# A change to a kernel

A Trainium2 kernel in Tile. Each change is traced through the code before it is run; then its result is given, and at the end why.

## The inputs

From the reference program:

~~~python
D_MODEL = 1024
BATCH = 1
SEQ = 512
DEPTH = 1
CHUNK = 128
RET_HEADS = 4
RET_DK = 128
RET_DV = 256
RET_QK_W = RET_HEADS * RET_DK
RET_V_W = RET_HEADS * RET_DV
SGU_GROUPS = 4
SGU_W = 1024
SGU_GW = SGU_W // SGU_GROUPS
D_FF = 2816
CONV_W = 3
ROPE_BASE = 10000.0
EPS = 1e-6
IN_SPLITS = (RET_QK_W, RET_QK_W, RET_V_W, RET_V_W, SGU_W, SGU_W, D_MODEL, D_MODEL)
IN_W = sum(IN_SPLITS)
kernel_name = "hybrid_retention_sgu_convffn_block"
_drawn_inputs = setup_inputs
def setup_inputs(seed: int = 0) -> dict:
    key = jax.random.key(seed)
    ks = jax.random.split(key, 20)
    f32 = jnp.float32
    nrm = lambda k, shape, s: jax.random.normal(k, shape, f32) * s
    gamma0 = 1.0 - 2.0 ** (-5.0 - np.arange(RET_HEADS, dtype=np.float32))
    logit0 = jnp.asarray(np.log(gamma0) - np.log1p(-gamma0), f32)
    return {
        "x": nrm(ks[0], (BATCH, SEQ, D_MODEL), 1.0),
        "g_pre_mix": 1.0 + nrm(ks[1], (D_MODEL,), 0.05),
        "w_in": nrm(ks[2], (D_MODEL, IN_W), D_MODEL ** -0.5),
        "ret_decay_logit": logit0[None, :] + nrm(ks[3], (2, RET_HEADS), 0.1),
        "sgu_ln_g": 1.0 + nrm(ks[4], (SGU_W,), 0.05),
        "sgu_ln_b": nrm(ks[5], (SGU_W,), 0.02),
        "w_spatial": nrm(ks[6], (SGU_GROUPS, CHUNK, CHUNK), CHUNK ** -0.5),
        "b_spatial": nrm(ks[7], (SGU_GROUPS, CHUNK), 0.02),
        "w_ret_o": nrm(ks[8], (RET_V_W, D_MODEL), RET_V_W ** -0.5),
        "w_sgu_o": nrm(ks[9], (SGU_W, D_MODEL), SGU_W ** -0.5),
        "w_out": nrm(ks[10], (D_MODEL, D_MODEL), D_MODEL ** -0.5),
        "g_post_mix": 1.0 + nrm(ks[11], (D_MODEL,), 0.05),
        "g_pre_ffn": 1.0 + nrm(ks[12], (D_MODEL,), 0.05),
        "w_up": nrm(ks[13], (D_MODEL, 2 * D_FF), D_MODEL ** -0.5),
        "conv_w": nrm(ks[14], (CONV_W, 2 * D_FF), CONV_W ** -0.5),
        "conv_b": nrm(ks[15], (2 * D_FF,), 0.02),
        "w_down": nrm(ks[16], (D_FF, D_MODEL), D_FF ** -0.5),
        "g_post_ffn": 1.0 + nrm(ks[17], (D_MODEL,), 0.05),
    }
def setup_inputs(seed=0):
    import zlib
    import numpy as np
    out = dict(_drawn_inputs(seed))
    spreads = {}
    factors = {'sgu_ln_b': 4.193, 'b_spatial': 4.633, 'conv_b': 3.396}
    for name, (base, spread) in spreads.items():
        noise = np.random.default_rng([zlib.crc32(name.encode()), seed]).standard_normal(out[name].shape)
        drawn = base * np.exp(spread * noise) if base else spread * noise
        out[name] = __import__('jax').numpy.asarray(drawn.astype(out[name].dtype))
    for name, factor in factors.items():
        out[name] = (out[name] * factor).astype(out[name].dtype)
    return out
~~~

## The kernel

This version passes the check below. Parts that the changes do not touch are left out, as marked.

~~~python
from contextlib import ExitStack
import numpy as np
import concourse.bass as bass
import concourse.tile as tile
from concourse import mybir
from concourse.masks import make_identity
from concourse._compat import with_exitstack
F32 = mybir.dt.float32
F32R = mybir.dt.float32r
AF = mybir.ActivationFunctionType
ALU = mybir.AluOpType
P = 128
D = 1024
S = 512
NT = S // P
KD = D // P
DFF = 2816
NF = DFF // P
H = 4
DK = 128
DV = 256
EPS = 1e-6
NW = 146
SV0, U0, GATE0, GATE1 = 24, 32, 40, 72
UW = 4
LOOK = 4
NBLK = 66
WARM = 17
RES_OUT = 6
DOWN0 = NW - NF
DP = 9
WHOLE = NF - 2 * DP
EAGER = 8
UP0 = DOWN0 - 2 * NF
EARLY = 4
QK = (4, 0, 5, 1, 6, 2, 7, 3)
COUPLES = [(i, i + 1) for i in range(4, 22, 2)]
PRE, FFNG, LNG, LNB = 0, 8, 16, 24
CW, CB = 32, 32 + 3 * 2 * NF
DEC = CB + 2 * NF
NPAR = DEC + 8
@with_exitstack
def tile_block(ctx: ExitStack, tc, xT, x, wall, par, cs, wsp, bsp, gpost, gffn, out):
    nc = tc.nc
    sb = ctx.enter_context(tc.tile_pool(name="sb", bufs=1))
    pp = ctx.enter_context(tc.tile_pool(name="pp", bufs=8, space=bass.MemoryType.PSUM))
    dp_ = ctx.enter_context(tc.tile_pool(name="dp", bufs=1, space=bass.MemoryType.DRAM))
    uid = [0]
    def nm(s):
        uid[0] += 1
        return f"{s}_{uid[0]}"
    def blk(dt=F32, n="blk", shape=(P, S)):
        return sb.tile(list(shape), dt, tag="blk", bufs=NBLK, name=nm(n))
    pads = {"hi192": 16, "lo64": 32}
    def pad(n):
        if n in pads:
            const("pad_" + n, [P, pads.pop(n)])
    def hi192(n, dt=F32R):
        pad("hi192")
        return sb.tile([P, S], dt, tag="hi192", bufs=5, name=nm(n))
    def lo64(n, dt=F32R):
        pad("lo64")
        return sb.tile([P, S], dt, tag="lo64", bufs=5, name=nm(n))
    def tmp(n="tmp", shape=(P, S)):
        return sb.tile(list(shape), F32, tag="tmp", bufs=6, name=nm(n))
    def halves(n):
        return [blk(n=n), blk(n=n)]
    def small(n, w, bufs=2):
        return sb.tile([P, w], F32, tag=n, bufs=bufs, name=nm(n))
    def ps(shape=(P, S)):
        return pp.tile(list(shape), F32, tag="ps", name=nm("ps"))
    def const(n, shape):
        return sb.tile(list(shape), F32, tag=n, bufs=1, name=n)
    def copy(o, i):
        return nc.scalar.activation(out=o, in_=i, func=AF.Copy)
    def two(t):
        return t.rearrange("p (n c) -> p n c", n=2)
    def turns(t, f=None):
        v_ = t.rearrange("p (n c) -> p c n", n=2)
        return v_ if f is None else v_[:, f, :]
    def in_turn(o):
        return o.rearrange("p (c n) -> p n c", n=2)
    def as32(t):
        return t.bitcast(F32)
    low = [None]
    def split(hi, lo, src):
        copy(hi, src)
        low[0] = nc.vector.tensor_sub(lo, src, as32(hi)).ins
    RES1 = NW - 22 - 44
    RES0 = RES1 - RES_OUT
    FORMS = ("B11", "B21", "T1", "T2", "T3", "T4", "B22")
    units = []
    i = 0
    while i < NW:
        pair = [(f, i) for f in FORMS]
        if i == SV0:
# ... lines 97 to 99 left out
            i = U0
        elif U0 + UW <= i < GATE0:
            units += pair
            i += 2
        elif GATE0 <= i < GATE1:
            units += pair[:4] + [("blk", i + 2)] + pair[4:] + [("blk", i + 3)]
            i += 4
        elif i == UP0 + 2 * COUPLES[0][0]:
            for a, b in COUPLES:
                pair = [(f, UP0 + 2 * a) for f in FORMS]
                units += pair[:4] + [("blk", UP0 + 2 * b)] + pair[4:] + [("blk", UP0 + 2 * b + 1)]
            i = UP0 + 2 * COUPLES[-1][1] + 2
        elif i == DOWN0:
            for _ in range(2):
                pairs = [[("q", i + j), ("t", i + j)] for j in range(DP)]
# ... lines 115 to 121 left out
    v = nc.vector
    w_ready, w_pos, w_held, w_raw = {}, [0, 0], [0], {}
    def raw_tile():
        return sb.tile([P, 1024], F32, tag="raw", bufs=4, name=nm("raw"))
    AT_64, AT_192 = 16, 48
    def slot(n, at=0, w=1024):
        return sb.tile([P, 1088], F32R, tag="w4", bufs=9, name=nm(n))[:, at : at + w]
    def w_block(i):
        raw = raw01[i] if i < 2 else raw_tile()
        resident = RES0 <= i < RES1
        if i > 1:
            nc.sync.dma_start(raw, wall[i])
        if resident:
            hi, lo = [], []
            for c in range(2):
                h_, l_ = blk(F32R, "wh"), blk(F32R, "wl")
                split(h_, l_, raw[:, c * S : (c + 1) * S])
                hi.append(h_)
                lo.append(l_)
        else:
            at = AT_192 if i >= DOWN0 else AT_64 if UP0 <= i < UP0 + EARLY else 0
            hi, lo = slot("wh", at), slot("wl", at)
            if i < 2:
                first_blocks(i, hi, lo, raw)
            else:
                with behind():
                    split(hi, lo, raw)
        return hi, lo
    def w_form(form, i):
        if form == "B11":
            a, b = raw_tile(), raw_tile()
            nc.sync.dma_start(a, wall[i])
            nc.sync.dma_start(b, wall[i + 1])
            w_raw["B11"], w_raw["B12"] = a[:, :S], a[:, S:]
            w_raw["B22"], w_raw["B21"] = b[:, :S], b[:, S:]
        elif form == "T1":
            t = raw_tile()
            w_raw["T1"], w_raw["T2"], w_raw["T3"], w_raw["T4"] = t[:, :S], t[:, S:], w_raw["B12"], t[:, S:]
            nc.vector.tensor_add(w_raw["T1"], w_raw["B11"], w_raw["B12"])
            if i < UP0:
                nc.vector.tensor_add(w_raw["T3"], w_raw["B12"], w_raw["B22"])
            else:
                nc.gpsimd.dma_start(w_raw["T3"], wall[i + 1, :, :S], accum_op=ALU.add)
            eng = nc.vector if i < GATE0 or i >= UP0 else nc.gpsimd
            eng.tensor_tensor(out=w_raw["T2"], in0=w_raw["T1"], in1=w_raw["B22"], op=ALU.add)
        elif form == "T4":
            eng = nc.vector if i < GATE0 or i >= UP0 else nc.gpsimd
            eng.tensor_tensor(out=w_raw["T4"], in0=w_raw["T2"], in1=w_raw["B21"], op=ALU.add)
        w = slot("wf", 0, 1088)
        lo, hi = w[:, AT_64 : AT_64 + S], w[:, S + AT_192 : 2 * S + AT_192]
        split(hi, lo, w_raw[form])
        return hi, lo
    def w_down(form, i):
        if form == "q":
            raw = w_raw["q"] = raw_tile()
            nc.sync.dma_start(raw, wall[i])
            raw = raw[:, : 3 * 256]
        else:
            b, raw = w_raw["q"], raw_tile()
            two = "p (n c) -> p n c"
            nc.vector.tensor_tensor(
                out=raw[:, :512].rearrange(two, n=2), in0=b[:, :512].rearrange(two, n=2),
                in1=b[:, None, 768:].to_broadcast([P, 2, 256]), op=ALU.add,
            )
            nc.vector.tensor_add(raw[:, 512:768], raw[:, :256], b[:, 256:512])
            nc.vector.tensor_add(raw[:, 768:], raw[:, 512:768], b[:, 512:768])
        w = 768 if form == "q" else 1024
        at = 0 if form == "q" and (i - DOWN0) % (DP + WHOLE // 2) < 2 else AT_192
        hi, lo = slot("dh", at, w), slot("dl", at, w)
        split(hi, lo, raw)
        return hi, lo
    s_sum, s_22 = {}, {}
    def w_sv(form, kp):
        def load(n):
            raw = raw_tile()
            nc.sync.dma_start(raw, wall[SV0 + 2 * n + kp])
            return raw
        def add(raw):
            for i in range(2):
                v.tensor_add(s_sum[kp][i], s_sum[kp][i], raw[:, i * S : (i + 1) * S])
        hi, lo = slot("sh"), slot("sl")
        if form == "s11":
            s_sum[kp] = halves("sb")
            for i in range(2):
                nc.sync.dma_start(s_sum[kp][i], wall[SV0 + kp, :, i * S : (i + 1) * S])
        elif form == "sT1":
            add(load(2))
        elif form == "sT2":
            s_22[kp] = load(3)
            add(s_22[kp])
        elif form == "s22":
            split(hi, lo, s_22[kp])
        elif form == "sT3":
            raw = load(2)
            nc.gpsimd.dma_start(raw, wall[SV0 + 6 + kp], accum_op=ALU.add)
            split(hi, lo, raw)
        elif form == "s21":
            split(hi, lo, load(1))
            for i in range(2):
                f = slice(i * S, (i + 1) * S)
                nc.gpsimd.dma_start(s_sum[kp][i], wall[SV0 + 2 + kp, :, f], accum_op=ALU.add)
        if form in ("s11", "sT1", "sT2", "sT4"):
            for i in range(2):
                f = slice(i * S, (i + 1) * S)
                split(hi[:, f], lo[:, f], s_sum[kp][i])
        return hi, lo
    def w_unit(u):
        return w_block(u[1]) if u[0] == "blk" else (w_down if u[0] in "qt" else w_sv if u[0][0] == "s" else w_form)(*u)
    def w_size(u):
        return 2 if u[0] in ("blk", "q", "t") or u[0][0] == "s" else 1
    def w_get(look=LOOK):
        i = w_pos[0]
        w_pos[0] += 1
        room = 2 * look + (2 if w_size(units[i]) == 2 else 0)
        n = sum(w_size(u) for u in units[i : w_pos[1]])
        while w_pos[1] < len(units) and (w_pos[1] <= i or n + w_size(units[w_pos[1]]) <= max(room, 9 if look == LOOK else 0)):
            u = units[w_pos[1]]
            w_ready[w_pos[1]] = w_unit(u)
            w_pos[1] += 1
            n += w_size(u)
        return w_ready.pop(i)
    def mm3(o, ah, al, bh, bl, start, stop, skip=False):
        nc.tensor.matmul(o, ah, bh, start=start, stop=False, skip_group_check=skip)
        nc.tensor.matmul(o, ah, bl, start=False, stop=False, skip_group_check=skip)
        nc.tensor.matmul(o, al, bh, start=False, stop=stop, skip_group_check=skip)
# ... lines 247 to 251 left out
    PIECES = slice(0, P), slice(P, S), slice(S, 2 * S)
    HALVES = slice(0, S), slice(S, 2 * S)
    for wp in PIECES[:2]:
        nc.scalar.dma_start(raw01[0][:, wp], wall[0, :, wp])
    nc.sync.dma_start(x01[0][:, T0], xT[0, :, T0])
    nc.sync.dma_start(part[:, : PRE + KD], par[:, : PRE + KD])
    nc.sync.dma_start(x01[0][:, T1], xT[0, :, T1])
    nc.sync.dma_start(raw01[0][:, PIECES[2]], wall[0, :, PIECES[2]])
    nc.sync.dma_start(x01[1], xT[1])
    for f in HALVES:
        nc.sync.dma_start(raw01[1][:, f], wall[1, :, f])
    nc.sync.dma_start(part[:, PRE + KD :], par[:, PRE + KD :])
    wact = const("wact", [P, 16])
    copy(wact, nc.const_aps.tensor(0.0, (P, 16), F32))
    warm = nc.const_aps.tensor(1.0, (P, 2 * P), mybir.dt.bfloat16)
    def col(i):
        return part[:, i : i + 1]
    xh, xl, xg = [], [], {}
    def x_piece(k, t, f):
        return two(t[:, 2 * f.start : 2 * f.stop]) if k == 0 else two(t)[:, :, f]
    def x_high(k, t, f=slice(0, 256)):
        return nc.scalar.activation(out=two(xh[k])[:, :, f], in_=x_piece(k, t, f), func=AF.Copy, scale=col(PRE + k))
    def load_x(k):
        xh.append(blk(F32R, "xh"))
        xl.append(blk(F32R, "xl"))
        if k < 2:
            return x01[k]
        t = tmp("xT")
        nc.sync.dma_start(t, xT[k])
        with behind():
            x_high(k, t)
        return t
    def x_low(k, t, f=slice(0, 256)):
        return nc.vector.scalar_tensor_tensor(
            out=two(xl[k])[:, :, f], in0=x_piece(k, t, f), scalar=col(PRE + k), in1=as32(two(xh[k])[:, :, f]),
            op0=ALU.mult, op1=ALU.subtract,
        )
    lasts = []
    def behind():
        both = ExitStack()
        for ins in lasts:
            both.enter_context(tc.issue_after(ins))
        return both
    def first_blocks(i, hi, lo, raw):
        last = {}
        def w_high(f, eng=copy):
            return eng(hi[:, f], raw[:, f])
        def w_low(f):
            return nc.vector.tensor_sub(lo[:, f], raw[:, f], as32(hi[:, f]))
# ... lines 301 to 311 left out
    def x_scaled(k, t):
        xg[k] = blk(n="xg")
        o = xg[k]
        if k == 0:
            o = o.rearrange("p (n s c) -> p s n c", n=2, s=2)
            t = t.rearrange("p (s n c) -> p s n c", n=2, s=2)
        nc.scalar.activation(out=o, in_=t, func=AF.Copy, scale=col(PRE + k))
# ... lines 319 to 321 left out
    for _ in range(WARM):
        nc.tensor.matmul(qk[7][:, 0 : 2 * P], warm[:, 0:P], warm, start=True, stop=True)
    xts = []
    for k in range(KD):
# ... lines 326 to 332 left out
        if k == 2:
            copy(hold[:, 0:16], as32(xl[1])[:, 0:16])
        wh, wl = w_get(1 if k < 4 else LOOK if k < KD - 1 else 2)
        if k == 0:
            for half in range(2):
                for f in (X0, X1) if half == 0 else (slice(0, 256),):
                    for a, b in ((wh, xh), (wl, xh), (wh, xl)):
                        for m in range(4 * half, 4 * half + 4):
                            nc.tensor.matmul(
                                qk[m][:, 2 * f.start : 2 * f.stop], a[:, m * P : (m + 1) * P], turns(b[0], f),
                                start=a is wh and b is xh and f.start == 0, stop=False, skip_group_check=True,
                            )
            continue
        if k > 1 and (k - 2) % 4 < 2:
            x_scaled(k - 2, xts[k - 2])
        for m in QK if k == KD - 1 else range(8):
# ... lines 349 to 351 left out
    def x_forms(k, a=None, b=None, forms=forms):
        a, b = a or xg[k], b or xg[k + 4]
        s_ = blk(n="xs")
        nc.vector.tensor_sub(s_[:, T0], a[:, T1], b[:, T1])
        nc.vector.tensor_sub(s_[:, T1], s_[:, T0], a[:, T0])
        nc.vector.tensor_sub(a[:, T0], a[:, T0], a[:, T1])
        nc.vector.tensor_add(a[:, T1], b[:, T0], s_[:, T1])
        for names, s_ in (("S1", "S2"), s_), (("S3", "S4"), a):
            h_, l_ = blk(F32R, "sh"), blk(F32R, "sl")
            split(h_, l_, s_)
            for n, t in zip(names, (T0, T1)):
                forms[n].append((h_[:, t], l_[:, t]))
# ... lines 364 to 366 left out
    nhalf = const("nhalf", [P, 16])
    nc.gpsimd.memset(nhalf, -0.5)
    def rsqrt(o, v, scale, w):
        t = small("rs", 16, 4)
        nc.gpsimd.tensor_scalar(
            out=t[:, :w], in0=v, scalar1=scale, scalar2=EPS, op0=ALU.mult, op1=ALU.add
        )
        nc.gpsimd.tensor_tensor(out=o, in0=t[:, :w], in1=nhalf[:, :w], op=ALU.pow)
    ss = const("ss", [P, 16])
    for t in range(NT):
# ... lines 377 to 393 left out
    nc.scalar.activation(out=la, in_=la, func=AF.Exp)
    v.tensor_scalar(out=lb, in0=la, scalar1=2.0, scalar2=None, op0=ALU.add)
    v.reciprocal(out=lb, in_=lb)
    v.tensor_mul(la, la, lb)
    v.tensor_mul(lb, la, la)
    v.tensor_scalar(out=lc, in0=lb, scalar1=1.0 / 21, scalar2=None, op0=ALU.mult)
    for c in range(19, 1, -2):
        v.scalar_tensor_tensor(
            out=lc, in0=lc, scalar=1.0 / c, in1=lb, op0=ALU.add, op1=ALU.mult
        )
    v.scalar_tensor_tensor(out=lc, in0=lc, scalar=1.0, in1=la, op0=ALU.add, op1=ALU.mult)
    with behind():
        v.tensor_scalar(out=lg, in0=lgt, scalar1=0.0, scalar2=None, op0=ALU.min)
    v.scalar_tensor_tensor(
        out=lg, in0=lc, scalar=-2.0, in1=lg, op0=ALU.mult, op1=ALU.add
    )
    v.tensor_scalar(out=lg[:, 4:8], in0=lg[:, 4:8], scalar1=-1.0, scalar2=None, op0=ALU.mult)
    def iota(o, pattern, base, mult):
        nc.gpsimd.iota(
            o, pattern=pattern, base=base, channel_multiplier=mult,
            allow_small_or_imprecise_dtypes=True,
        )
# ... lines 416 to 433 left out
    for i, m in enumerate(QK):
# ... lines 435 to 437 left out
        else:
            copied = copy(two(raw[m]), in_turn(qk[m])).ins
    for i, m in enumerate(QK):
        swapped[m] = blk(n="swap")
        for a, b in ((0, 64), (64, 0)):
            nc.gpsimd.dma_start(swapped[m][a : a + 64], raw[m][b : b + 64])
    rb = ps()
    for t in range(NT):
# ... lines 446 to 453 left out
    with tc.issue_after(copied):
        spread = copy(rbc, rb).ins
    copy(wst[:, 0:1], rbc[:, 0:1])
    v.tensor_mul(cosr, cosr, rbc)
    lasts[:] = spread, v.tensor_mul(sinr, sinr, rbc).ins
    def power(o, e, g):
        nc.scalar.activation(out=o, in_=e, func=AF.Exp, scale=lg[:, g : g + 1])
    def decays(h):
        w, o = near[:, (2 + h % 2) * P : (3 + h % 2) * P], tmp("dec")
        v.tensor_scalar(out=w, in0=near[:, :P], scalar1=lg[:, h : h + 1], scalar2=None, op0=ALU.mult)
        v.scalar_tensor_tensor(
            out=w, in0=near[:, P : 2 * P], scalar=lg[:, 4 + h : 5 + h], in1=w, op0=ALU.mult, op1=ALU.add
        )
        q = o.rearrange("p (q n) -> p q n", q=4)
        for i in (0, 3):
            nc.scalar.activation(out=q[:, i], in_=w, func=AF.Exp)
        power(q[:, 1], dist[:, 2 * P : 3 * P], h)
        power(q[:, 2], dist[:, :P], 4 + h)
        return o
    def rotary(m):
        a, b = blk(n="rot"), swapped[m]
        v.tensor_mul(a, raw[m], cosr)
        v.tensor_mul(b, b, sinr)
        v.tensor_add(a, a, b)
        return a
    def four(t):
        return t.rearrange("p (i n c) -> p i n c", i=2, n=2)
    def four_in_turn(o):
        return o.rearrange("p (i c n) -> p i n c", i=2, n=2)
    def parts(src, n, held=True):
        h_, l_ = (hi192(n), lo64(n)) if held else (blk(F32R, n), blk(F32R, n))
        split(h_, l_, src)
        return h_, l_
    def parts_in_turn(src, n):
        h_, l_ = blk(F32R, n), blk(F32R, n)
        split(four(h_), four(l_), four_in_turn(src))
        return h_, l_
    hd = {}
    def prep(h):
        k = rotary(4 + h)
        kp = parts(k, "k")
        q = rotary(h)
        qp = parts_in_turn(q, "q")
        xi = tmp("xi")
        for i, g in enumerate((4 + h, h)):
            power(xi[:, i * 256 : (i + 1) * 256], xe[:, i * 256 : (i + 1) * 256], g)
        v.tensor_mul(q, q, xi)
        hd[h] = [qp, kp, parts(q, "qx"), k]
    def k_rows(h):
        k = hd[h][3]
        p = ps()
        for t in range(NT):
            nc.tensor.transpose(p[:, t * P : (t + 1) * P], k[:, t * P : (t + 1) * P], ident)
        kt = tmp("kt")
        v.tensor_mul(
            kt.rearrange("p (t d) -> p t d", t=NT),
            p.rearrange("p (t d) -> p t d", t=NT),
            zt[:, h, :, None].to_broadcast([P, NT, P]),
        )
        hd[h][3] = parts(kt, "kz")
# ... lines 514 to 528 left out
    def v_evac(acc, nh):
        for t in range(NT):
            h_, l_ = blk(F32R, "vh"), blk(F32R, "vl")
            nc.scalar.activation(out=h_, in_=acc[t], func=AF.Copy, scale=rstd[:, t : t + 1])
            v.scalar_tensor_tensor(
                out=l_, in0=acc[t], scalar=rstd[:, t : t + 1], in1=as32(h_),
                op0=ALU.mult, op1=ALU.subtract,
            )
            vh[t, nh], vl[t, nh] = h_, l_
# ... lines 538 to 563 left out
    def states(h):
        nh, e = h // 2, slice((h % 2) * DV, (h % 2 + 1) * DV)
        kh, kl = hd[h][3]
        s = ps()
        for d in range(2):
            for i in range(2):
                t = 2 * d + i
                c = slice(t * P, (t + 1) * P)
                mm3(s[:, d * DV : (d + 1) * DV], kh[:, c], kl[:, c], turns(vh[t, nh][:, e]), turns(vl[t, nh][:, e]),
                    i == 0, i == 1)
        return parts_in_turn(s, "st")
# ... lines 575 to 602 left out
    def shift(o, r):
        nc.gpsimd.tensor_tensor(out=o, in0=o, in1=r, op=ALU.mult)
    def scaled_to(t, r, o):
        nc.scalar.activation(out=t, in_=t, func=AF.Identity, scale=r, bias=o)
    def normed(h):
        nh, e = h // 2, slice((h % 2) * DV, (h % 2 + 1) * DV)
        for n in range(NT):
            scaled_to(o_sb[n, nh][:, e], orstd[:, h, n : n + 1], oshift[:, h, n : n + 1])
# ... lines 611 to 617 left out
        held = {}
# ... lines 619 to 632 left out
        def x_(k0, t):
            return lambda k: (xh[k0 + k][:, t], xl[k0 + k][:, t])
        def s_(n):
            return lambda k: forms[n][k]
        def save(n, bank, t0, nh):
            held[n] = [blk(n="sv") for _ in range(2)]
            for t in range(2):
                svz[t0 + t, nh] = held[n][t]
                saved[n] = copy(held[n][t], bank[t]).ins
        def gelu(t, nh, src):
            z = svz[t, nh]
            nc.scalar.activation(out=z, in_=src, func=AF.Gelu_apprx_tanh, scale=rstd[:, t : t + 1])
        def finish(n, bank, t0, nh, sub):
            for t in range(2):
                a, b = (bank[t], held[n][t]) if sub != "held" else (held[n][t], bank[t])
                (v.tensor_sub if sub else v.tensor_add)(held[n][t], a, b)
                gelu(t0 + t, nh, held[n][t])
# ... lines 650 to 657 left out
        for _ in zip(product(b2, s_("S4"), False, True), product(b0, s_("S3"), False, False)):
# ... lines 659 to 669 left out
    def sv_stats(ts):
        for t in ts:
            for nh in range(2):
                v.bn_stats(out=sst[:, t, nh, :], in_=svz[t, nh])
            v.bn_aggr(out=smv[:, t, :], in_=sst[:, t].rearrange("p a b -> p (a b)"))
    def sv_scale():
        v.tensor_scalar(out=sshift, in0=smv[:, :, 0], scalar1=-1.0, scalar2=None, op0=ALU.mult)
        rsqrt(srstd, smv[:, :, 1], 1.0, NT)
        shift(sshift, srstd)
    def sv_norm(q, ts=range(NT)):
        for t in ts:
            scaled_to(svz[t, q], srstd[:, t : t + 1], sshift[:, t : t + 1])
    ogh, ogl = [], []
    def transposed(src, hi, lo, fs=range(4)):
        for f in fs:
            p = ps()
            for t in range(NT):
                nc.tensor.transpose(p[:, t * P : (t + 1) * P], src[t][:, f * P : (f + 1) * P], ident)
            h_, l_ = blk(F32R, "gh"), blk(F32R, "gl")
            split(h_, l_, p)
            hi.append(h_)
            lo.append(l_)
    gate = []
    def g_evac(acc, nh):
        for t in range(NT):
            g = blk(n="g") if nh else tmp("g")
            nc.scalar.activation(out=g, in_=acc[t], func=AF.Silu, scale=rstd[:, t : t + 1])
            if nh:
                gate.append(g)
            else:
                v.tensor_mul(o_sb[t, 0], o_sb[t, 0], g)
    def row_sums():
        rw = ps()
        for n, w in enumerate(wst_parts):
            i = nc.tensor.matmul(rw, ones, w, start=n == 0, stop=n == 1)
        copy(rws, rw)
        return i.ins
    def more_forms(n):
        for k in (n, n + 4):
            t = tmp("xT")
            nc.gpsimd.dma_start(t, xT[k])
            x_scaled(k, t)
        x_forms(n)
# ... lines 713 to 740 left out
    for n, _ in enumerate(gen):
# ... lines 742 to 749 left out
    def f_block(ah, al, n, between=None):
        wh, wl = w_get()
        o = ps()
        for k in range(n):
            if between and k == n // 2:
                between()
            c = slice(k * P, (k + 1) * P)
            mm3(o, wh[:, c], wl[:, c], turns(ah[k]), turns(al[k]), k == 0, k == n - 1)
        return o
    class Pair:
        def __init__(self, func, alloc, a=None, scale=None):
            self.func, self.t, self.scale = func, [alloc(), alloc()], scale
            self.h, self.l, self.forms = a or (xh, xl, forms)
            self.b = [ps() for _ in range(3)]
            self.two = in_turn if a is None else two
        def product(self, b, act, first, w=None):
            wh, wl = w or w_get()
            o = self.b[b][:, T0]
            for k in range(4):
                c = slice(k * P, (k + 1) * P)
                h_, l_ = act(k)
                for n, (w_, a_) in enumerate(((wh, h_), (wh, l_), (wl, h_))):
                    self.last = nc.tensor.matmul(
                        o, w_[:, c], a_, start=first and k == n == 0, stop=k == 3 and n == 2,
                        skip_group_check=True,
                    )
            return self.two(o)
        def x(self, first, t):
            if self.h is xh:
                return lambda k: (turns(self.h[first + k][:, t]), turns(self.l[first + k][:, t]))
            f = slice(t.start // 2, t.stop // 2)
            return lambda k: (turns(self.h[first + k], f), turns(self.l[first + k], f))
        def s(self, n):
            return lambda k: [turns(i) for i in self.forms[n][k]]
        def part1(self):
            c0, c1 = self.t
            def second():
                o = self.product(1, self.x(4, T0), True)
                self.sum = v.tensor_add(two(c0[:, T0]), o, two(c0[:, T0])).ins
            o = self.product(0, self.x(0, T0), True)
            copy(two(c0[:, T0]), o)
            second()
            self.product(2, self.s("S1"), True)
            o = self.product(0, self.s("S2"), False)
            self.copied = copy(two(c1[:, T0]), o).ins
            if self.scale is not None:
                v.tensor_mul(c0[:, T0], c0[:, T0], self.scale[:, T0])
        def part2(self):
            c0, c1 = self.t
            o = self.product(0, self.s("S3"), False)
            copy(two(c1[:, T1]), o)
            v.tensor_sub(two(c1[:, T1]), self.two(self.b[2][:, T0]), two(c1[:, T1]))
            self.w = w_get(), w_get()
        def part3(self):
            c0, c1 = self.t
            o = self.product(0, self.x(4, T1), False, self.w[0])
            if self.scale is None:
                copy(two(c0[:, T1]), o)
            else:
                v.tensor_mul(two(c0[:, T1]), o, two(self.scale[:, T1]))
                nc.scalar.activation(out=c0, in_=c0, func=self.func)
            o = self.product(2, self.s("S4"), False, self.w[1])
            v.tensor_sub(two(c1[:, T0]), o, two(c1[:, T0]))
            if self.scale is not None:
                v.tensor_mul(c1, c1, self.scale)
                nc.scalar.activation(out=c1, in_=c1, func=self.func)
    bst = lo64("bst", F32)
    nc.gpsimd.dma_start(bst, bsp.rearrange("g p -> (g p)")[None, :].to_broadcast([P, S]))
    uT, late = [], None
    U_HOMES = [lambda: lo64("u", F32), lambda: hi192("u", F32)] + [lambda: blk(n="u")] * 2 + [lambda: hi192("u", F32)] * 4
# ... lines 820 to 845 left out
    def mix(j):
        gs = slice((j // 2) * P, (j // 2 + 1) * P)
        add = tmp("add", (P, P))
        v.scalar_tensor_tensor(
            out=add, in0=rws[:, gs], scalar=col(LNB + j), in1=bst[:, gs],
            op0=ALU.mult, op1=ALU.add,
        )
        o = ps()
# ... lines 854 to 862 left out
        v.scalar_tensor_tensor(
            out=m.rearrange("p (t q) -> p t q", t=NT),
            in0=o.rearrange("p (t q) -> p t q", t=NT),
            scalar=col(LNG + j),
            in1=add[:, None, :].to_broadcast([P, NT, P]),
            op0=ALU.mult,
            op1=ALU.add,
        )
        v.tensor_mul(uT[j], m, uT[j])
# ... lines 872 to 875 left out
    def gated_pair(ah, al, late=None):
        p = Pair(AF.Sigmoid, lambda: tmp("sig"), None, rbc)
        with tc.issue_after(late.last.ins) if late else ExitStack():
            p.part1()
        if late:
            with tc.issue_after(p.last.ins):
                late.part3()
        o = [f_block(ah, al, KD)]
        p.part2()
        o.append(f_block(ah, al, KD, p.part3))
        return zip(o, p.t)
# ... lines 887 to 895 left out
    for j in range(KD // 2):
        for i, (o, t) in enumerate(gated_pair(yh, yl)):
            v.tensor_mul(two(t), in_turn(o), two(t))
            nc.gpsimd.tensor_tensor(out=t, in0=t, in1=r[2 * j + i], op=ALU.add)
            h_, l_ = blk(F32R, "mh"), blk(F32R, "ml")
            split(h_, l_, t)
            mh.append(h_)
            ml.append(l_)
    def bcast(src, n):
        t = halves(n)
        for i in range(2):
            nc.gpsimd.dma_start(t[i], src[None, i * S : (i + 1) * S].to_broadcast([P, S]))
        return t
    class Down:
        def __init__(self, ah, al, nk, res):
            self.a, self.nk, self.res = (ah, al), nk, res
            self.acc = [[ps(), ps()] for _ in range(NT)]
            for k in range(nk - res):
                wh, wl = w_get()
                for t in range(NT):
                    for n in range(2):
                        f = slice(n * S, (n + 1) * S)
                        self.mms(t, k, n, wh[:, f], wl[:, f])
            self.held = [w_get() for _ in range(res)]
        def mms(self, t, k, n, bh, bl):
            c = slice(t * P, (t + 1) * P)
            ah, al = self.a[0][k][:, c], self.a[1][k][:, c]
            o = self.acc[t][n]
            nc.tensor.matmul(o, ah, turns(bh), start=k == 0, stop=False)
            nc.tensor.matmul(o, ah, turns(bl), start=False, stop=False)
            nc.tensor.matmul(o, al, turns(bh), start=False, stop=k == self.nk - 1)
        def finish(self, t, n):
            for i, (wh, wl) in enumerate(self.held):
                self.mms(t, self.nk - self.res + i, n, wh[n], wl[n])
            return self.acc[t][n]
    def mean_square(q, i, p):
        j = tmp("junk")
        return nc.scalar.activation(out=j, in_=p, func=AF.Square, scale=D ** -0.5, accum_out=q[:, i : i + 1]).ins
    def row_scale(q):
        s_, o = small("qs", 1, 4), small("qr", 1, 4)
        v.scalar_tensor_tensor(
            out=s_, in0=q[:, 0:1], scalar=EPS, in1=q[:, 1:2], op0=ALU.add, op1=ALU.add
        )
        nc.gpsimd.tensor_tensor(out=o, in0=s_, in1=nhalf[:, 0:1], op=ALU.pow)
        return o
    gpm = bcast(gpost, "gpm")
    h2h, h2l = [], []
    h2forms = {n: [] for n in ("S1", "S2", "S3", "S4")}
    x1 = [[dp_.tile([P, S], F32, tag=f"x1_{t}{n}", name=f"x1_{t}{n}") for n in range(2)] for t in range(NT)]
# ... lines 945 to 947 left out
    def norms(t, acc):
# ... lines 949 to 956 left out
        for n in range(2):
# ... lines 958 to 962 left out
            last = mean_square(q, n, xt[n])
            nc.gpsimd.dma_start(x1[t][n], xt[n])
        return (xt, q), squared, last
    def scaled(xt, q):
        sc, zs = row_scale(q), []
        for n in range(2):
            z = tmp("xn")
            v.tensor_scalar(
                out=z, in0=xt[n], scalar1=sc, scalar2=None, op0=ALU.mult
            )
            zs.append(z)
        return zs
# ... lines 975 to 993 left out
    def h2_rows(t, pf):
        for k in range(KD):
            if t == 0 and k % 2 == 0:
                h2.append(halves("h2"))
            half, at = (T0, T1)[k % 2], (t % 2) * 64
            nc.scalar.activation(
                out=two(h2[k // 2][t // 2][:, half])[:, :, at : at + 64], in_=in_turn(pf[k]), func=AF.Copy, scale=col(FFNG + k)
            )
    early_w, early_o = [], []
    def early(e, q, ks=range(KD)):
        if q == ks[0] == 0:
            early_w.append(w_get(1))
            early_o.append(ps())
        wh, wl = early_w[e]
        f, half = slice(q * 256, (q + 1) * 256), slice(q * P, (q + 1) * P)
        for k in ks:
            c = slice(k * P, (k + 1) * P)
            mm3(early_o[e][:, f], wh[:, c], wl[:, c], turns(h2h[k], half), turns(h2l[k], half), k == 0, k == KD - 1)
# ... lines 1012 to 1030 left out
        rows2, _, _ = turn(2, zs[2])
    for e in range(1, EARLY):
        early(e, 0, range(KD if e < EARLY - 1 else half))
    rows3, last3, _ = turn(3, zs[3])
# ... lines 1035 to 1041 left out
    def conv(o, m):
        c = tmp("cv")
        nc.scalar.activation(
            out=c, in_=o, func=AF.Identity, scale=col(CW + 3 * m + 1), bias=col(CB + m)
        )
        v.scalar_tensor_tensor(
            out=c[:, 1:S], in0=o[:, 0 : S - 1], scalar=col(CW + 3 * m), in1=c[:, 1:S],
            op0=ALU.mult, op1=ALU.add,
        )
        v.scalar_tensor_tensor(
            out=c[:, 0 : S - 1], in0=o[:, 1:S], scalar=col(CW + 3 * m + 2), in1=c[:, 0 : S - 1],
            op0=ALU.mult, op1=ALU.add,
        )
        return c
    def gated(ca, cb):
        nc.scalar.activation(out=ca, in_=ca, func=AF.Gelu_apprx_tanh)
        gp.append(blk(n="gp") if len(gp) < 2 * DP else (hi192, lo64)[len(gp) % 2]("gp", F32))
        v.tensor_mul(gp[-1], ca, cb)
    def two_parts(t, split=split):
        h_, l_ = blk(F32R, "fh"), blk(F32R, "fl")
        split(h_, l_, t)
        return h_, l_
    def split_added(hi, lo, src):
        copy(hi, src)
        nc.scalar.activation(out=lo, in_=as32(hi), func=AF.Copy, scale=-1.0)
        nc.gpsimd.dma_start(lo, src, accum_op=ALU.add)
    firsts = []
    def down_forms(j):
        a, b = gp[2 * j], gp[2 * j + 1]
        if j > 1:
            first = blk(F32R, "fa")
            first = first[:, T0], first[:, T1]
        else:
            if j == 0:
                firsts.extend((hi192("fa"), lo64("fa")))
            first = [t[:, (T0, T1)[j]] for t in firsts]
        split(*first, a[:, T0])
        s_ = blk(n="fs")
        v.tensor_sub(s_[:, T0], a[:, T1], b[:, T1])
        v.tensor_sub(s_[:, T1], s_[:, T0], a[:, T0])
        v.tensor_sub(a[:, T0], a[:, T0], a[:, T1])
        v.tensor_add(a[:, T1], b[:, T0], s_[:, T1])
        apart = split_added if j < EAGER else split
        sh, sl = two_parts(s_, apart)
        forms_ = dict(zip(("A11", "S1", "S2"), (first, (sh[:, T0], sl[:, T0]), (sh[:, T1], sl[:, T1]))))
        if j > 1:
            for (h_, l_), n in ((two_parts(b, apart), ("A12", "A22")), (two_parts(a, apart), ("S3", "S4"))):
                forms_.update((n, (h_[:, t], l_[:, t])) for n, t in zip(n, (T0, T1)))
        else:
            for (h_, l_), parts_ in (
                ((hi192("fh"), lo64("fl")), (("A12", b, T0), ("S4", a, T1))),
                ((blk(F32R, "fh"), blk(F32R, "fl")), (("S3", a, T0), ("A22", b, T1))),
            ):
                for (n, src, t), to in zip(parts_, (T0, T1)):
                    forms_[n] = h_[:, to], l_[:, to]
                    apart(*forms_[n], src[:, t])
        dforms.append(forms_)
    def tile_done(i, o):
        gated(*(conv(t, 2 * i + s_) for s_, t in enumerate(o)))
        if i in (7, 9, 11, 13, 17, NF - 1):
            down_forms(len(dforms))
    def h2_forms(k):
        (a0, a1), (b0, b1) = h2[k // 2], h2[k // 2 + 2]
        s1, s2 = blk(n="xs"), blk(n="xs")
        v.tensor_sub(s1, a1, b1)
        v.tensor_sub(s2, s1, a0)
        v.tensor_sub(a0, a0, a1)
        v.tensor_add(b0, b0, s2)
        for n, s_ in (("S1", s1), ("S2", s2), ("S3", a0), ("S4", b0)):
            h_, l_ = blk(F32R, "sh"), blk(F32R, "sl")
            split(h_, l_, s_)
            h2forms[n] += [(h_[:, t], l_[:, t]) for t in (T0, T1)]
    couples = dict(COUPLES)
    i = 0
    while i < NF:
        if i in couples:
            p = Pair(None, lambda: tmp("c"), (h2h, h2l, h2forms))
            p.part1()
            o = [f_block(h2h, h2l, KD)]
            p.part2()
            o.append(f_block(h2h, h2l, KD, p.part3))
            tile_done(i, p.t)
            tile_done(i + 1, o)
            i += 2
        else:
            o = []
            for e in (2 * i, 2 * i + 1):
                o.append(early_o[e] if e < EARLY else f_block(h2h, h2l, KD))
            tile_done(i, o)
            for k in {0: (0,), 1: (2,)}.get(i, ()):
                h2_forms(k)
            i += 1
    UNITS = (("q", 0, "A11"), ("q", 2, "A12"), ("q", 1, "S4"), ("t", 0, "S1"), ("t", 2, "S2"), ("t", 1, "S3"), ("t", 3, "A22"))
    M1, M2, M3, M5, M6, M7, M4, M8 = range(8)
    whole = []
    def products(m, j, steps={}, look=LOOK, ahead=None):
        for n, (unit, at, act) in enumerate(UNITS):
            if n in (0, 3):
                with tc.issue_after(ahead) if ahead else ExitStack():
                    wh, wl = w_get(look)
            if j == 0:
                m[n] = ps()
            f = slice(at * 256, (at + 1) * 256)
            ah, al = dforms[j][act]
            for t in range(2):
                c = slice(t * P, (t + 1) * P)
                o = m[n][:, t * 256 : (t + 1) * 256]
                for i, (a_, w_) in enumerate(((ah, wh), (ah, wl), (al, wh))):
                    nc.tensor.matmul(
                        o, a_[:, c], turns(w_[:, f]), start=j == t == i == 0,
                        stop=j == DP - 1 and i == 2 and n not in (M2, M3, M4), skip_group_check=True,
                    )
            steps.get(n, lambda: None)()
    def add_whole(m, t, gs, ws, last=False):
        c = slice(t * P, (t + 1) * P)
        for n, b in enumerate(((M2, M3), (M4, M8))[t // 2]):
            o = m[b][:, (t % 2) * 256 : (t % 2 + 1) * 256]
            for g, (wh, wl) in zip(gs, ws):
                for k in range(2):
                    f = slice(k * S + n * 256, k * S + (n + 1) * 256)
                    ah, al = whole[2 * g + k]
                    for i, (a_, w_) in enumerate(((ah, wh), (ah, wl), (al, wh))):
                        nc.tensor.matmul(
                            o, a_[:, c], turns(w_[:, f]), start=b == M8 and t == 2 and g == k == i == 0,
                            stop=last and g == gs[-1] and k == 1 and i == 2, skip_group_check=True,
                        )
    m = {}
    m[M8] = ps()
    late = list(range(len(dforms), DP))
    c11, c12, c21, c22 = c4 = hi192("c", F32), lo64("c", F32), blk(n="c"), blk(n="c")
    e1, e3, uu, yy = tmp("e1"), tmp("e3"), tmp("uu"), tmp("yy")
    def after6():
        v.tensor_add(uu, m[M6], e1)
        v.tensor_sub(c12, m[M5], uu)
        v.tensor_add(c12, c12, e3)
    freed = []
    def after7():
        v.tensor_add(e1, m[M7], uu)
        freed.append(v.tensor_sub(yy, m[M5], e1).ins)
        v.tensor_add(c22, c22, yy)
    steps = {
        M1: lambda: copy(e1, m[M1]),
        M2: lambda: v.tensor_add(c11, m[M2], e1),
        M3: lambda: copy(e3, m[M3]),
        M6: after6, M7: after7,
        M4: lambda: v.tensor_add(c21, m[M4], e1),
    }
    for j in range(DP):
        if j < WHOLE:
            whole.append(two_parts(gp[2 * DP + j]))
        if j in (1, 2, 4):
            down_forms(late.pop(0))
        products(m, j, *((steps, LOOK - 1) if j == DP - 1 else ()))
        if j in (3, 5):
            w = w_get()
            for t in range(NT):
                add_whole(m, t, [j // 2 - 1], [w], j == 5)
            if j == 5:
                copy(c22, m[M8])
    gpf = []
    qn = [small("q", 4, 4) for _ in range(NT)]
    zg = []
    def first_share(t):
        zg.append(blk(n="zg"))
        for i in range(2):
            src = c4[2 * (t // 2) + i][:, (t % 2) * 256 : (t % 2 + 1) * 256]
            j = tmp("junk")
            nc.scalar.activation(out=j[:, :256], in_=src, func=AF.Square, scale=D ** -0.5, accum_out=qn[t][:, 2 + i : 3 + i])
            with tc.issue_after(low[0]):
                v.tensor_mul(zg[t][:, i * 256 : (i + 1) * 256], src, gpf[0][:, i * 256 : (i + 1) * 256])
        v.tensor_add(qn[t][:, 0:1], qn[t][:, 2:3], qn[t][:, 3:4])
    m, ww = {}, []
    e1, uu, xx, yy = (blk(n="e") for _ in range(4))
    ahead = []
    def token(t):
        if not ww:
            ww.extend([w_get(), w_get()])
        xt = halves("x1")
        for n in range(2):
            nc.sync.dma_start(xt[n], x1[t][n])
        add_whole(m, t, (0, 1), ww, True)
        z, zs_ = blk(n="z"), blk(n="zs")
        last, ahead[:] = list(ahead), []
        banks = (((M2, e1), (M3, xx)), ((M4, uu), (M8, yy)))[t // 2]
# ... lines 1226 to 1228 left out
        def sums(i):
            b, e = banks[i]
            f = halves_[t % 2]
            pin(v.tensor_add(z[:, halves_[i]], m[b][:, f], e[:, f]))
            j = tmp("junk")
            nc.scalar.activation(
                out=j[:, :256], in_=z[:, halves_[i]], func=AF.Square, scale=D ** -0.5, accum_out=qn[t][:, 2 + i : 3 + i]
            )
        def weighted(i):
            pin(v.tensor_mul(zs_[:, halves_[i]], z[:, halves_[i]], gpf[1][:, halves_[i]]))
        def first_sum():
            pin(v.scalar_tensor_tensor(
                out=qn[t][:, 0:1], in0=qn[t][:, 2:3], scalar=EPS, in1=qn[t][:, 0:1], op0=ALU.add, op1=ALU.add
            ))
        sc, s_2 = small("qr", 1, 4), small("qs", 1, 4)
        def scale():
            pin(v.tensor_add(s_2, qn[t][:, 0:1], qn[t][:, 3:4]))
            nc.gpsimd.tensor_tensor(out=sc, in0=s_2, in1=nhalf[:, 0:1], op=ALU.pow)
        sums(0)
        if t == NT - 1:
# ... lines 1249 to 1255 left out
        else:
            weighted(0)
            first_sum()
            if end:
                rows(*last, (0,), pin)
            sums(1)
            if last:
                rows(*last, (1,) if end else (0,), pin)
            scale()
            weighted(1)
            if last and not end:
                rows(*last, (1,))
        ahead[:] = t, xt, zs_, sc
    def rows(t, xt, zs_, sc, which, pin=lambda i: i):
        zt = (zg[t], zs_)
        for i, (a, b) in enumerate(((0, 512), (512, 768), (768, 1024)) if t == NT - 1 else ((0, 512), (512, 1024))):
            if a // S in which:
                f = slice(a % S, a % S + b - a)
                o = zt[a // S][:, f]
                pin(v.scalar_tensor_tensor(
                    out=o, in0=o, scalar=sc, in1=xt[a // S][:, f], op0=ALU.mult, op1=ALU.add
                ))
                (nc.sync, nc.scalar)[i % 2].dma_start(out[t, :, a:b], o)
    def after6():
        v.tensor_add(uu, m[M6], e1)
        v.tensor_sub(xx, m[M5], uu)
        token(0)
    def after7():
        v.tensor_add(uu, m[M7], uu)
        v.tensor_sub(yy, m[M5], uu)
    steps = {M1: lambda: copy(e1, m[M1]), M6: after6, M7: after7}
    for j in range(DP):
        products(m, j, steps if j == DP - 1 else {}, LOOK - (j == 0), freed[0] if j == 1 else None)
        if j == 0:
            gpf.extend((hi192("gpf", F32), lo64("gpf", F32)))
            for i in range(2):
                nc.gpsimd.dma_start(gpf[i], gffn[None, i * S : (i + 1) * S].to_broadcast([P, S]))
        if 1 < j < 2 + NT:
            first_share(j - 2)
    m[M8] = ps()
    for t in (2, 1, 3):
        token(t)
    rows(*ahead, (0, 1))
def _parts(a, n, w):
    k = a.shape[0] // P
    return a.reshape(k, P, n, w).transpose(2, 1, 0, 3).reshape(n, P, k * w)
def _rows(a):
    return a.reshape(a.shape[0] // P, P, a.shape[1])
def _turns(a, n=256):
    return a.reshape(*a.shape[:-1], -1, n, 2).swapaxes(-1, -2)
def _first(a):
    f = a[:1].reshape(1, P, 2, 2, P).swapaxes(2, 3).reshape(1, P, S)
    return np.concatenate([f, a[1:]])
def _pairs(a):
    return _turns(a.reshape(4, 2, P, S).transpose(0, 2, 1, 3)).reshape(4, P, 2 * S)
def _inter(a, b):
    return np.stack([a, b], 1).reshape(2 * a.shape[0], *a.shape[1:])
def _two(a):
    b = _parts(a, 8, P).reshape(4, 2, P, 2, S)
    return np.stack([
        np.concatenate([b[:, 0, :, 0], b[:, 1, :, 0]], -1), np.concatenate([b[:, 1, :, 1], b[:, 0, :, 1]], -1),
    ], 1)
def _up(a):
    for i, _ in COUPLES:
        b, c = a[2 * i].reshape(P, 2, S), a[2 * i + 1].reshape(P, 2, S)
        a[2 * i : 2 * i + 2] = np.stack([
            np.concatenate([b[:, 0], c[:, 0]], -1), np.concatenate([c[:, 1], b[:, 1]], -1),
        ])
    return a
def _gates(a, w):
    return np.concatenate([_two(a), _parts(w, 8, P).reshape(4, 2, P, 1024)], 1).reshape(16, P, 1024)
def _quads(a):
    b = a.reshape(DP, 2, P, 2, 256)
    return np.concatenate([b[:, 0, :, 0], b[:, 1, :, 1], b[:, 1, :, 0], b[:, 0, :, 1]], -1)
def _down(a):
    r = 2 * DP * P
    return np.concatenate([
        p for n in range(2) for c in [a[:, n * S : (n + 1) * S]]
        for p in (_quads(c[:r]), c[r:].reshape(WHOLE // 2, 2, P, S).transpose(0, 2, 1, 3).reshape(-1, P, 1024))
    ])
def _cols(a):
    return np.ascontiguousarray(a.reshape(-1, P).T)
def _rope():
    half = DK // 2
    inv = (1.0 / (np.float32(10000.0) ** (np.arange(half, dtype=np.float32) / np.float32(half)))).astype(np.float32)
    ang = (np.arange(S, dtype=np.float32)[None, :] * inv[:, None]).astype(np.float32).astype(np.float64)
    c, s = np.cos(ang), np.sin(ang)
    return np.stack([np.concatenate([c, c]), np.concatenate([-s, s])]).astype(np.float32)
def kernel(**inputs):
# ... lines 1345 to 1350 left out
    up = i["w_up"]
    wall = np.concatenate([
        _rows(np.concatenate([q, k], 1)),
        _pairs(vv[:, :S]), _pairs(vv[:, S:]),
# ... lines 1355 to 1359 left out
        _turns(_rows(i["w_out"]).reshape(KD, P, 2, S)).reshape(KD, P, D),
        _up(_inter(_parts(up[:, :DFF], NF, P), _parts(up[:, DFF:], NF, P))),
        _down(_turns(i["w_down"], P).reshape(DFF, D)),
    ])
    assert wall.shape == (NW, P, 1024)
    cw = i["conv_w"].reshape(3, 2, NF, P).transpose(3, 2, 1, 0).reshape(P, -1)
    cb = i["conv_b"].reshape(2, NF, P).transpose(2, 1, 0).reshape(P, -1)
    par = np.concatenate([
        _cols(i["g_pre_mix"]), _cols(i["g_pre_ffn"]), _cols(i["sgu_ln_g"]), _cols(i["sgu_ln_b"]), cw, cb,
        np.broadcast_to(i["ret_decay_logit"].reshape(1, 8), (P, 8)),
    ], 1)
    arrays = {
        "xT": _first(x.T.reshape(KD, P, S)),
        "x": x.reshape(NT, P, D),
        "wall": wall,
        "par": par,
        "cs": _rope(),
# ... lines 1377 to 1383 left out
    args = [
        nc.dram_tensor(n, a.shape, mybir.dt.from_np(a.dtype), kind="ExternalInput").ap()
        for n, a in arrays.items()
    ]
    o = nc.dram_tensor("out", (NT, P, D), F32, kind="ExternalOutput").ap()
# ... lines 1389 to 1393 left out
~~~

## The check

Each version is built for the chip and then run in the instruction-level simulator with its race detector on. The run must end, and the outputs must be finite and agree with the reference within bounds. A version can fail by a data race, a semaphore race, a deadlock, NaN or inf, wrong values, a read of memory that it has not written, or a refusal by the build. The simulator fills memory that was never written with NaN and refuses most reads of bytes that still belong to an earlier tile. Tile gives a tile its slot at its first write; tiles of one tag take their slots in the order in which the code first writes them, while other ready work may be reordered; a deadlock over slots is found when the kernel is built. The race detector takes semaphore waits and drains, with what follows from them, as order. Queue order serves between TensorE's matmuls and transposes, except in the row-tile case below; on another engine it does not order a compute instruction's write after an earlier compute instruction's read, whatever the distance. It also counts as data races, when nothing orders them, two engines on one PSUM bank and 32-partition quadrant, reads included; two matmuls from different row tiles of one tiling mode into one bank and quadrant; and two Pool instructions in which different Q7 cores both read or both write the same 16 partitions, the cores being counted from each operand's start partition. A wait on an engine's compute instruction covers its earlier compute instructions. Most reads of SBUF or PSUM bytes last written under another tensor's name are refused, padding included.

## Change 1, to the kernel above

~~~diff
--- before.py
+++ after.py
@@ -35,6 +35,7 @@
 EARLY = 4
 QK = (4, 0, 5, 1, 6, 2, 7, 3)
 COUPLES = [(i, i + 1) for i in range(4, 22, 2)]
+T4_ADDED = [UP0 + 2 * i for i, _ in COUPLES[:2]]
 PRE, FFNG, LNG, LNB = 0, 8, 16, 24
 CW, CB = 32, 32 + 3 * 2 * NF
 DEC = CB + 2 * NF
@@ -164,12 +165,14 @@
                 nc.gpsimd.dma_start(w_raw["T3"], wall[i + 1, :, :S], accum_op=ALU.add)
             eng = nc.vector if i < GATE0 or i >= UP0 else nc.gpsimd
             eng.tensor_tensor(out=w_raw["T2"], in0=w_raw["T1"], in1=w_raw["B22"], op=ALU.add)
-        elif form == "T4":
+        elif form == "T4" and i not in T4_ADDED:
             eng = nc.vector if i < GATE0 or i >= UP0 else nc.gpsimd
             eng.tensor_tensor(out=w_raw["T4"], in0=w_raw["T2"], in1=w_raw["B21"], op=ALU.add)
         w = slot("wf", 0, 1088)
         lo, hi = w[:, AT_64 : AT_64 + S], w[:, S + AT_192 : 2 * S + AT_192]
         split(hi, lo, w_raw[form])
+        if form == "T2" and i in T4_ADDED:
+            nc.gpsimd.dma_start(w_raw["T4"], wall[i + 1, :, S:], accum_op=ALU.add)
         return hi, lo
     def w_down(form, i):
         if form == "q":
@@ -1098,7 +1101,7 @@
         dforms.append(forms_)
     def tile_done(i, o):
         gated(*(conv(t, 2 * i + s_) for s_, t in enumerate(o)))
-        if i in (7, 9, 11, 13, 17, NF - 1):
+        if i in (7, 9, 11, 13, 17):
             down_forms(len(dforms))
     def h2_forms(k):
         (a0, a1), (b0, b1) = h2[k // 2], h2[k // 2 + 2]
@@ -1189,7 +1192,7 @@
     for j in range(DP):
         if j < WHOLE:
             whole.append(two_parts(gp[2 * DP + j]))
-        if j in (1, 2, 4):
+        if j in (0, 2, 4, 5):
             down_forms(late.pop(0))
         products(m, j, *((steps, LOOK - 1) if j == DP - 1 else ()))
         if j in (3, 5):
@@ -1289,6 +1292,7 @@
         if j == 0:
             gpf.extend((hi192("gpf", F32), lo64("gpf", F32)))
             for i in range(2):
+                copy(gpf[i][:, 0:1], c12[:, 0:1])
                 nc.gpsimd.dma_start(gpf[i], gffn[None, i * S : (i + 1) * S].to_broadcast([P, S]))
         if 1 < j < 2 + NT:
             first_share(j - 2)
~~~

### Trace

1. The hunks.
- `T4_ADDED`: with NW = 146 and NF = 22, DOWN0 = 124 and UP0 = 80. `COUPLES[:2]` is (4,5), (6,7), so the list is [88, 92].
- `w_form`: for i = 88 and 92 the VectorE add that forms T4 goes. After the T2 split, a GpSimd DMA accumulates `wall[i + 1, :, S:]` into `w_raw["T4"]`, tag `raw` (bufs 4).
- `tile_done`: `down_forms` no longer runs at i = 21.
- First down loop: `down_forms` runs at j in (0, 2, 4, 5). Tag `blk`.
- Second down loop: a ScalarE copy of `c12[:, 0:1]` into column 0 of each `gpf[i]`, before its DMA.

2. Is T4 the same value? `T2` and `T4` are both `t[:, S:]`. The old add was in place, T2 + B21. `b` is loaded from `wall[i + 1]` and `B21 = b[:, S:]`, so the DMA adds the same [128, 512] fp32 data. The Trainium skill, "DMA: Bandwidth & Descriptors", allows accumulation only from the GpSimd queue, which issues it here. Both sides are float32, so no cast is involved.

3. Is the accumulate ordered? FORMS runs B11, B21, T1, T2, blk, T3, T4, B22, blk. Form T1 writes T2. Form T2 reads it in `copy(hi, src)` on ScalarE and `tensor_sub(lo, src, ...)` on VectorE. The DMA is traced after `split(hi, lo, w_raw[form])`, so Tile makes the write wait for both readers. The T4 split is traced later and waits for the DMA's completion. The same page warns that a write landing between an accumulate's read and its write is lost. No other write touches `t[:, S:]` in that window, since the T3 accumulate targets `a[:, S:]`, another tile.

4. Slots of `raw`. Tiles a, b, t and the block's raw make four. The last read of t is still the T4 split. Tile b is read last at B22, and a at T3. The second block's raw takes a's slot after T3, as before. Lifetimes are unchanged.

5. Does the count of `dforms` work out? `tile_done` now makes five forms, 0 to 4; form j needs gp[2j+1], and form 4 at i = 17 needs only gp[9]. `late` = [5, 6, 7, 8], four pops for four trips. Form 5 is made at j=0, 6 at j=2, 7 at j=4, 8 at j=5. Each is appended before `products` uses `dforms[j]` at j = 5, 6, 7, 8. Form 8 uses `split` since 8 is not below EAGER, as before.

6. Peak of `blk` (66). Each form with j > 1 takes first, s_ and six parts, 8 tiles; it releases s_, a and b, a net of +5.
- Old order: form 5, whole0, whole1, form 6, whole2, form 7, whole3, form 8.
- New order: whole0, form 5, whole1, whole2, form 6, whole3, form 7, form 8.
All forms and whole tiles live into the second loop, so the final total is equal. Every form comes later, and an unmade form holds 2 tiles rather than 7. Form 8 follows the `add_whole` at j=3, which releases no `blk` tile. `c21` is first written at j=8, `c22` after j=5's products, both after form 8. The peak does not rise.

7. Does the later form starve a slot that TensorE needs? Form 8 is written before the weights fetched in `products(m, 5)`. Its slots come from the releases of forms 7 and earlier, which need only ScalarE, VectorE and DMA work. No new wait on a matmul arises.

8. Is the new copy legal and fed? `c12` is a `lo64` F32 tile, written whole in the first `after6` by `v.tensor_sub(c12, m[M5], uu)`, at j=8 of the first loop. The copy is fp32 SBUF to SBUF, [128, 1]. The DMA then overwrites all 512 columns. Tile orders this write after the copy's write, so `gpf` ends with the `gffn` values.

9. Can the copy block ScalarE in a cycle? It is now the first write of `gpf[i]` and needs a slot.
- `hi192` (5) holds `firsts[0]`, two `fh` and c11, which is 4. gp18 and gp20 are released by the whole splits at j=0 and j=2.
- `lo64` (5) holds `firsts[1]`, two `fl` and c12, also 4. gp19 and gp21 are released at j=1 and j=3.
One slot is free in each tag; holders from the left-out `turn`, `mix` and `norms` lines are not guessed at. `c12` depends on first-loop matmuls and on the copies e1 and e3, all traced earlier. Its ScalarE neighbours are weight splits, which do not wait on `gpf`.

10. No certain fault is found. The riskiest new access is the accumulating DMA into `t[:, S:]`, closed by its place after `split(hi, lo, w_raw[form])`. A slot deadlock from the reordered forms is the remaining possibility, and steps 6 and 7 count against it. The version should pass.

Verdict before the run: it passes the check (chance of passing: 85 in 100).

### Result

The version passed the check.

## Why change 1 passed

A near version deadlocked:

~~~text
DeadlockException: Deadlock detected!
Tile fl_1347_7936 (needed by I-7938, InstTensorTensor from kernel.py::89) is waiting for a slot of tag 'blk' of pool 'sb' (bufs=66); all of that tag's slots are held by c_1254_7377, fa_1081_6259, fa_1118_6492, fa_1184_6935, fa_1261_7386, fa_1292_7536, fa_1317_7729, fa_1340_7919, fh_1010_5790, fh_1014_5797, fh_1046_6028, fh_1050_6035, fh_1083_6267, fh_1085_6272, fh_1087_6277, fh_1120_6500, fh_1122_6505, fh_1124_6510, fh_1186_6943, fh_1188_6948, fh_1190_6953, fh_1259_7382, fh_1263_7394, fh_1265_7399, fh_1267_7404, fh_1282_7472, fh_1290_7532, fh_1294_7544, fh_1296_7549, fh_1298_7554, fh_1306_7613 [cut]
[cut]
~~~

From that version to this one:

~~~diff
--- before.py
+++ after.py
@@ -1193,5 +1193,5 @@
         if j < WHOLE:
             whole.append(two_parts(gp[2 * DP + j]))
-        if j in (0, 2, 4, 6):
+        if j in (0, 2, 4, 5):
             down_forms(late.pop(0))
         products(m, j, *((steps, LOOK - 1) if j == DP - 1 else ()))
~~~

The tightest place is tag `blk` (bufs=66) while form 8 is made. Counted from the code, since the message's list is cut, the tiles that need a slot at its last tile, that tile included and `c22` left out, are:
- forms 0 and 1: 2 × 4 = 8
- forms 2 to 7: 6 × 7 = 42
- four `whole` pairs: 8
- form 8: 7 kept tiles plus its source `a`, 8

That is 66 exactly, once `s_` and `b` are released.

Slots go at first write, in code order within a tag; this rule comes from the check's description. `if j in (0, 2, 4, 5)` writes form 8 before `copy(c22, m[M8])`, so `c22` takes the slot freed by `a`. The earlier kernel was protected the same way, with form 8 at j=4.

With (0, 2, 4, 6), `c22` comes first and 67 slots are needed. In the message, `c_1254` is `c22` by name order: `e1`, `e3`, `uu`, `yy` lie between it and `fh_1259`. `fa_1340` is the seventh `fa`, form 8. `fl_1347` is its last tile, the low part of `two_parts(a, apart)`, written by the `tensor_sub` in `split`. `a` is held until that write. The other forms are read again in the second loop, which follows products that need form 8.

The accumulating DMA and the `gpf` copy stand in both versions. Chip behaviour: not run.

The trace in hindsight. Step 6 decided it, by placing `c22` "after form 8". It compared orders without counting: the peak is exactly 66, no margin. It also missed that 65 kept tiles plus `c22` and `c21` make 67, so `c21` likely waits for form 0's release in the second loop.

Step 7 is false in "come from the releases of forms 7 and earlier". Those leave 60 held and 6 free against 8 needed; the last two come from form 8's own `s_` and `b`.

Step 4's choice of slot was a guess, and step 9 rested on left-out holders. The result settles the slot deadlock doubt of step 10.

To carry over. When a call that allocates tiles of a shared tag moves to a later loop trip, list the first writes of that tag that it now follows. Count the live tiles at its last allocation, source tiles included, against `bufs`.
